# The early adaLN modulation product turned round: the condition becomes the stationary operand, weights stream in 512-column chunks, and the result is transposed back through an identity; `w_ada` is split into early and late layouts

A Trainium2 kernel in raw Bass, reviewed for correctness before it was run.

## The reference

~~~python
import jax, jax.numpy as jnp
from jax import lax
import numpy as np
D_MODEL = 2048
BATCH = 1
SEQ = 128
DEPTH = 1
DEC_BATCH = 1
DEC_SEQ = 512
PAST_LEN = 128
GRID_W = 64
D_A = 1024
H_B = 32
HEAD_DIM = 64
D_B = H_B * HEAD_DIM
LORA_W = 96
LORA_A = 96
LORA_G = 256
N_DIR = 2
PEER_HEADS = 8
N_KEYS = 128
N_EXPERTS = N_KEYS * N_KEYS
D_KEY = 256
HALF_KEY = D_KEY // 2
PEER_TOPK = 16
TOKEN_BLOCK = 128
RMS_EPS = 1e-6
GN_EPS = 64e-5
IN_WIDTHS = (D_A, D_A, D_A, D_B, D_B, D_B, LORA_W, LORA_W, LORA_A, LORA_A, LORA_G, D_MODEL, D_MODEL)
D_IN = 3 * D_A + 3 * D_B + 2 * LORA_W + 2 * LORA_A + LORA_G + 2 * D_MODEL
kernel_name = "hybrid_conv_rwkv7_peer_prefix_dit"
def _rmsnorm(x, g):
    xf = x.astype(jnp.float32)
    y = xf * lax.rsqrt(jnp.mean(xf * xf, axis=-1, keepdims=True) + RMS_EPS)
    return (y * g.astype(jnp.float32)).astype(x.dtype)
def _conv3(x, w, axis):
    n = x.shape[axis]
    pad = [(0, 0)] * x.ndim
    pad[axis] = (1, 1)
    xp = jnp.pad(x, pad)
    prev = lax.slice_in_dim(xp, 0, n, axis=axis)
    nxt = lax.slice_in_dim(xp, 2, n + 2, axis=axis)
    return w[0] * prev + w[1] * x + w[2] * nxt
def _short_conv(u_b, u_c, u_x, conv_w, w_out_a, rows):
    z = u_c * u_x
    if rows is None:
        zc = _conv3(z, conv_w, axis=1)
    else:
        b_, t_, ch = z.shape
        half = ch // 2
        zg = z.reshape(b_, rows, GRID_W, ch)
        zh = _conv3(zg[..., :half], conv_w[:, :half], axis=2)
        zv = _conv3(zg[..., half:], conv_w[:, half:], axis=1)
        zc = jnp.concatenate([zh, zv], axis=-1).reshape(b_, t_, ch)
    return (u_b * zc) @ w_out_a
def _wkv_scan(r, w, k, v, a_vec, b_vec, S0, reverse):
    def step(S, inp):
        r_t, w_t, k_t, v_t, a_t, b_t = inp
        sa = jnp.einsum('bhvk,bhk->bhv', S, a_t)
        S = S * w_t[:, :, None, :] + sa[..., None] * b_t[:, :, None, :] + v_t[..., None] * k_t[:, :, None, :]
        return S, jnp.einsum('bhvk,bhk->bhv', S, r_t)
    xs = tuple(jnp.moveaxis(t, 1, 0) for t in (r, w, k, v, a_vec, b_vec))
    S_fin, out = lax.scan(step, S0, xs, reverse=reverse)
    return jnp.moveaxis(out, 0, 1), S_fin
def _rwkv7(r, k, v, wd, ad, gd, S0, w0, w_up, a0, a_up, g_up, k_k, k_a, r_k, ln_g, ln_b, w_o):
    b_, t_, _ = r.shape
    heads = lambda t: t.reshape(b_, t_, H_B, HEAD_DIM)
    rh, kh, vh = heads(r), heads(k), heads(v)
    kk = (kh * k_k.reshape(H_B, HEAD_DIM)).astype(jnp.float32)
    kk = (kk * lax.rsqrt(jnp.sum(kk * kk, axis=-1, keepdims=True) + 1e-12)).astype(r.dtype)
    S0 = S0.astype(r.dtype)
    outs, bonus, finals = [], [], []
    for d in range(N_DIR):
        w_log = -jax.nn.softplus(-(w0[d] + jnp.tanh(wd[d]) @ w_up[d])) - 0.5
        decay = heads(jnp.exp(-jnp.exp(w_log)))
        a = heads(jax.nn.sigmoid(a0[d] + ad[d] @ a_up[d]))
        kd = kh * (1 + (a - 1) * k_a.reshape(H_B, HEAD_DIM))
        o, S_fin = _wkv_scan(rh, decay, kd, vh, -kk, kk * a, S0[:, d], reverse=(d == 1))
        outs.append(o)
        finals.append(S_fin)
        bonus.append(jnp.sum(rh * kd * r_k, axis=-1, keepdims=True) * vh)
    o = (outs[0] + outs[1]).astype(jnp.float32)
    mu = jnp.mean(o, axis=-1, keepdims=True)
    var = jnp.mean(jnp.square(o - mu), axis=-1, keepdims=True)
    o = ((o - mu) * lax.rsqrt(var + GN_EPS)).astype(r.dtype)
    o = o * ln_g.reshape(H_B, HEAD_DIM) + ln_b.reshape(H_B, HEAD_DIM)
    o = o + bonus[0] + bonus[1]
    g = jax.nn.sigmoid(gd) @ g_up
    y = (o.reshape(b_, t_, D_B) * g) @ w_o
    return y, jnp.stack(finals, axis=1)
def _peer(h, w_q, sub_keys, u_tab, v_tab):
    b_, t_, dm = h.shape
    hb = h.reshape(-1, TOKEN_BLOCK, dm)
    def block(hx):
        q = (hx @ w_q).reshape(TOKEN_BLOCK, PEER_HEADS, 2, HALF_KEY)
        s = jnp.einsum('thpd,phkd->thpk', q, sub_keys)
        s1, i1 = lax.top_k(s[:, :, 0], PEER_TOPK)
        s2, i2 = lax.top_k(s[:, :, 1], PEER_TOPK)
        cand = (s1[..., :, None] + s2[..., None, :]).reshape(TOKEN_BLOCK, PEER_HEADS, PEER_TOPK * PEER_TOPK)
        ids = (i1[..., :, None] * N_KEYS + i2[..., None, :]).reshape(TOKEN_BLOCK, PEER_HEADS, PEER_TOPK * PEER_TOPK)
        top_s, pos = lax.top_k(cand, PEER_TOPK)
        eid = jnp.take_along_axis(ids, pos, axis=-1)
        g = jax.nn.softmax(top_s.astype(jnp.float32), axis=-1).astype(hx.dtype)
        act = jax.nn.gelu(jnp.einsum('td,thkd->thk', hx, u_tab[eid]))
        return jnp.einsum('thk,thkd->td', g * act, v_tab[eid])
    return lax.map(block, hb).reshape(b_, t_, dm)
def _layer(x, mod, S0, rows, norm1_g, norm2_g, w_in, conv_w, w_out_a, w0, w_up, a0, a_up, g_up,
           k_k, k_a, r_k, ln_g, ln_b, w_o, w_mix, w_q, sub_keys, u_tab, v_tab):
    sh1, sc1, gt1, sh2, sc2, gt2 = jnp.split(mod, 6, axis=-1)
    h = _rmsnorm(x, norm1_g) * (1 + sc1) + sh1
    cuts = [int(i) for i in np.cumsum(IN_WIDTHS)[:-1]]
    (u_b, u_c, u_x, r, k, v, wd_f, wd_b, ad_f, ad_b, gd, gate_a, gate_b) = jnp.split(h @ w_in, cuts, axis=-1)
    y_a = _short_conv(u_b, u_c, u_x, conv_w, w_out_a, rows)
    y_b, S_fin = _rwkv7(r, k, v, (wd_f, wd_b), (ad_f, ad_b), gd, S0, w0, w_up, a0, a_up, g_up,
                        k_k, k_a, r_k, ln_g, ln_b, w_o)
    merged = jax.nn.sigmoid(gate_a) * y_a + jax.nn.sigmoid(gate_b) * y_b
    x = x + gt1 * (merged @ w_mix)
    h2 = _rmsnorm(x, norm2_g) * (1 + sc2) + sh2
    x = x + gt2 * _peer(h2, w_q, sub_keys, u_tab, v_tab)
    return x, S_fin
def setup_inputs(seed: int = 0) -> dict:
    key = jax.random.key(seed)
    ks = iter(jax.random.split(key, 32))
    nrm = lambda shape, s: jax.random.normal(next(ks), shape, jnp.float32) * s
    L = DEPTH
    return {
        "x_prompt": nrm((BATCH, SEQ, D_MODEL), 1.0),
        "x_sample": nrm((DEC_BATCH, DEC_SEQ, D_MODEL), 1.0),
        "state_rwkv": nrm((DEC_BATCH, L, N_DIR, H_B, HEAD_DIM, HEAD_DIM), 0.5),
        "c": nrm((DEC_BATCH, D_MODEL), 1.0),
        "c_ctx": nrm((D_MODEL,), 1.0),
        "w_ada": nrm((L, D_MODEL, 6 * D_MODEL), 0.5 * D_MODEL ** -0.5),
        "b_ada": nrm((L, 6 * D_MODEL), 0.01),
        "norm1_g": 1.0 + nrm((L, D_MODEL), 0.1),
        "norm2_g": 1.0 + nrm((L, D_MODEL), 0.1),
        "w_in": nrm((L, D_MODEL, D_IN), D_MODEL ** -0.5),
        "conv_w": nrm((L, 3, D_A), 0.5),
        "w_out_a": nrm((L, D_A, D_MODEL), D_A ** -0.5),
        "w0": nrm((L, N_DIR, D_B), 1.0),
        "w_up": nrm((L, N_DIR, LORA_W, D_B), 0.5 * LORA_W ** -0.5),
        "a0": nrm((L, N_DIR, D_B), 0.1),
        "a_up": nrm((L, N_DIR, LORA_A, D_B), 0.5 * LORA_A ** -0.5),
        "g_up": nrm((L, LORA_G, D_B), LORA_G ** -0.5),
        "k_k": 0.85 + nrm((L, D_B), 0.05),
        "k_a": 1.0 + nrm((L, D_B), 0.05),
        "r_k": nrm((L, H_B, HEAD_DIM), 0.1),
        "ln_g": 1.0 + nrm((L, D_B), 0.1),
        "ln_b": nrm((L, D_B), 0.01),
        "w_o": nrm((L, D_B, D_MODEL), D_B ** -0.5),
        "w_mix": nrm((L, D_MODEL, D_MODEL), D_MODEL ** -0.5),
        "w_q": nrm((L, D_MODEL, PEER_HEADS * D_KEY), D_MODEL ** -0.5),
        "sub_keys": nrm((L, 2, PEER_HEADS, N_KEYS, HALF_KEY), HALF_KEY ** -0.5),
        "u_tab": nrm((L, N_EXPERTS, D_MODEL), D_MODEL ** -0.5),
        "v_tab": nrm((L, N_EXPERTS, D_MODEL), 0.5),
        "final_g": 1.0 + nrm((D_MODEL,), 0.1),
    }
def reference(x_prompt, x_sample, state_rwkv, c, c_ctx, w_ada, b_ada, norm1_g, norm2_g, w_in, conv_w,
              w_out_a, w0, w_up, a0, a_up, g_up, k_k, k_a, r_k, ln_g, ln_b, w_o, w_mix, w_q, sub_keys,
              u_tab, v_tab, final_g):
    rows = x_sample.shape[1] // GRID_W
    xp, xs = x_prompt, x_sample
    new_states = []
    for l in range(DEPTH):
        lp = (norm1_g[l], norm2_g[l], w_in[l], conv_w[l], w_out_a[l], w0[l], w_up[l], a0[l], a_up[l],
              g_up[l], k_k[l], k_a[l], r_k[l], ln_g[l], ln_b[l], w_o[l], w_mix[l], w_q[l], sub_keys[l],
              u_tab[l], v_tab[l])
        mod_ctx = (jax.nn.silu(c_ctx) @ w_ada[l] + b_ada[l])[None, None, :]
        mod_lat = (jax.nn.silu(c) @ w_ada[l] + b_ada[l])[:, None, :]
        S0_ctx = jnp.zeros((xp.shape[0], N_DIR, H_B, HEAD_DIM, HEAD_DIM), xp.dtype)
        xp, S_ctx = _layer(xp, mod_ctx, S0_ctx, None, *lp)
        new_states.append(S_ctx)
        xs, _ = _layer(xs, mod_lat, state_rwkv[:, l], rows, *lp)
    y_prompt = _rmsnorm(xp, final_g)
    y_sample = _rmsnorm(xs, final_g)
    new_state_rwkv = jnp.stack(new_states, axis=1)
    return (y_prompt, y_sample, new_state_rwkv)
_drawn_inputs = setup_inputs
def setup_inputs(seed=0):
    import zlib
    import numpy as np
    out = dict(_drawn_inputs(seed))
    spreads = {}
    factors = {'state_rwkv': 8.0, 'b_ada': 2.871, 'k_k': 26.677, 'ln_g': 4.888, 'ln_b': 47.477}
    for name, (base, spread) in spreads.items():
        noise = np.random.default_rng([zlib.crc32(name.encode()), seed]).standard_normal(out[name].shape)
        drawn = base * np.exp(spread * noise) if base else spread * noise
        out[name] = __import__('jax').numpy.asarray(drawn.astype(out[name].dtype))
    for name, factor in factors.items():
        out[name] = (out[name] * factor).astype(out[name].dtype)
    return out
~~~

## The kernel before

This version passed the check below.

Parts that the change does not touch are left out, as marked.

~~~python
from contextlib import ExitStack
import numpy as np
import concourse.bass as bass
from concourse import mybir
F32 = mybir.dt.float32
F32R = mybir.dt.float32r
U32 = mybir.dt.uint32
ALU = mybir.AluOpType
ACT = mybir.ActivationFunctionType
AX = mybir.AxisListType
P = 128
D = 2048
KT = D // P
T_PROMPT, T_SAMPLE = 128, 512
NT = T_PROMPT + T_SAMPLE
NB = NT // P
HALF = NT // 2
GRID_W = 64
D_A = 1024
ZT = D_A // P
HEAD = 64
NJ = D // P
LORA = 96
PEER_HEADS = 8
N_KEYS = 128
TOPK = 16
UK = 8
MOD_EARLY = 3 * KT
E_TILES = N_KEYS
E_GROUP = 8
RMS_EPS, GN_EPS, KK_EPS = 1e-6, 64e-5, 1e-12
DECAY_RATE = float(np.exp(-0.5))
GROUPS = ((0, 0, T_PROMPT), (1, T_PROMPT, NT))
# ... lines 34 to 37 left out
class WeightStream:
    def __init__(self, nc, ctx, name, dram):
        self.dram = dram
        self.raw = ctx.enter_context(nc.sbuf_tensor(name + "_raw", [P, 2, UK * P], F32))
        self.hi = ctx.enter_context(nc.sbuf_tensor(name + "_hi", [P, 2, UK * P], F32R))
        self.lo = ctx.enter_context(nc.sbuf_tensor(name + "_lo", [P, 2, UK * P], F32R))
        self.loaded = [nc.alloc_semaphore(f"{name}_loaded{s}") for s in range(2)]
        self.hi_done = nc.alloc_semaphore(name + "_hi_done")
        self.lo_done = nc.alloc_semaphore(name + "_lo_done")
        self.used = nc.alloc_semaphore(name + "_used")
    def load(self, sync, r, slot):
        if not is_zero(r):
            sync.wait_ge(self.lo_done, 2 * r + slot - 1)
        sync.dma_start(self.raw[:, slot, :], row(self.dram, 2 * r + slot)).then_inc(self.loaded[slot], 16)
    def split_hi(self, act, r, slot):
        act.wait_ge(self.loaded[slot], 16 * r + 16)
        if not is_zero(r):
            act.wait_ge(self.used, 2 * r + slot - 1)
        act.activation(self.hi[:, slot, :], self.raw[:, slot, :], ACT.Copy).then_inc(self.hi_done, 1)
    def split_lo(self, dve, r, slot):
        dve.wait_ge(self.hi_done, 2 * r + slot + 1)
# ... lines 59 to 65 left out
            w_hi = self.hi[:, slot, k * P:(k + 1) * P]
            w_lo = self.lo[:, slot, k * P:(k + 1) * P]
            for n, (w, x) in enumerate(((w_hi, x_hi), (w_hi, x_lo), (w_lo, x_hi))):
                for a in range(2):
                    last = pe.matmul(out[:, a, 0:HALF], w, x[:, k0 + k, a * HALF:(a + 1) * HALF],
                                     start=(start and k == 0 and n == 0),
                                     stop=(stop and k == UK - 1 and n == 2))
        last.then_inc(self.used, 1)
def is_zero(i):
    return isinstance(i, int) and i == 0
def at(i):
    return slice(i, i + 1) if isinstance(i, int) else bass.ds(i, 1)
def row(dram, i):
    return dram[i]
def full_product(ws, pe, r, out, x_hi, x_lo):
    ws.products(pe, r, 0, out, x_hi, x_lo, 0, True, False)
    ws.products(pe, r, 1, out, x_hi, x_lo, UK, False, True)
def modulation(nc, io, mod, cond):
    M = MOD_EARLY
    with ExitStack() as ctx:
        sb = lambda name, shape: ctx.enter_context(nc.sbuf_tensor(name, shape, F32))
        sem = lambda name: nc.alloc_semaphore(name)
        ada = sb("ada", [P, 4, KT * P])
        sig = sb("cond_sig", [P, KT, 2])
        bias = sb("b_ada", [P, 6 * KT])
        ps = ctx.enter_context(nc.psum_tensor("mod_ps", [P, 2, 512], F32))
        small_loaded, sig_done = sem("m_small"), sem("m_sig")
        ada_loaded = [sem(f"m_ada{s}") for s in range(4)]
        cond_done, tile_done, mod_done = sem("m_cond"), sem("m_tile"), sem("m_done")
        block = ctx.enter_context(nc.Block())
        def load_tiles(queue, slots):
            for s in slots:
                queue.dma_start(ada[:, s, :], io["w_ada"][s]).then_inc(ada_loaded[s], 16)
            with queue.Fori(1, M // 4) as i:
                for s in slots:
                    queue.wait_ge(tile_done, 4 * i + s - 3)
                    queue.dma_start(ada[:, s, :], row(io["w_ada"], 4 * i + s)).then_inc(ada_loaded[s], 16)
        @block.sync
        def _(sync):
            sync.dma_start(cond[:], io["c_pair"]).then_inc(small_loaded, 16)
            sync.dma_start(bias[:], io["b_ada"]).then_inc(small_loaded, 16)
            load_tiles(sync, (0, 2))
        @block.scalar
        def _(act):
            act.wait_ge(small_loaded, 32)
            act.activation(sig[:], cond[:], ACT.Sigmoid).then_inc(sig_done, 1)
            load_tiles(act, (1, 3))
        @block.vector
        def _(dve):
            dve.wait_ge(small_loaded, 32)
            dve.wait_ge(sig_done, 1)
            dve.tensor_tensor(cond[:], cond[:], sig[:], ALU.mult).then_inc(cond_done, 1)
            with dve.Fori(0, M // 8) as i:
                for half in range(2):
                    dve.wait_ge(tile_done, 8 * i + 4 * half + 4)
                    dve.tensor_tensor(mod[:, bass.ds(8 * i + 4 * half, 4), :],
                                      ps[:, half, 0:8].rearrange("p (m g) -> p m g", g=2),
                                      bias[:, bass.ds(8 * i + 4 * half, 4), None].to_broadcast((P, 4, 2)),
                                      ALU.add).then_inc(mod_done, 1)
        @block.tensor
        def _(pe):
            def body(i, first):
                for s in range(8):
                    if s % 4 == 0 and not first:
                        pe.wait_ge(mod_done, 2 * i + s // 4 - 1)
                    pe.wait_ge(ada_loaded[s % 4], 32 * i + 16 * (s // 4) + 16)
                    for k in range(KT):
                        last = pe.matmul(ps[:, s // 4, 2 * (s % 4):2 * (s % 4) + 2],
                                         ada[:, s % 4, k * P:(k + 1) * P], cond[:, k, :],
                                         start=(k == 0), stop=(k == KT - 1))
                    last.then_inc(tile_done, 1)
            pe.wait_ge(cond_done, 1)
            body(0, True)
            with pe.Fori(1, M // 8) as i:
                body(i, False)
def norm(nc, io, name, x, gain, scale, shift, out_hi=None, out_lo=None, x_dram=None, out_dram=None):
    with ExitStack() as ctx:
        sb = lambda n, shape: ctx.enter_context(nc.sbuf_tensor(name + n, shape, F32))
        sem = lambda n: nc.alloc_semaphore(name + n)
        ones, g, amp, eps = sb("ones", [P, P]), sb("gain", [P, KT]), sb("amp", [P, KT, 2]), sb("eps", [P, 3])
        sq, rstd, out = sb("sq", [P, 2, NT]), sb("rstd", [P, NT]), sb("out", [P, 2, NT])
        ps = ctx.enter_context(nc.psum_tensor(name + "ps", [P, 2, 512], F32))
        loaded, squared, summed, rooted = (sem(s) for s in ("ld", "sq_d", "sum", "root"))
        x_loaded = [sem(f"xld{n}") for n in range(KT // 4)]
        amp_done, rstd_done, scaled, shifted, hi_done, lo_done, *stored = (
            sem(s) for s in ("amp_d", "rstd_d", "scaled", "shift", "hi_d", "lo_d", "stored0", "stored1"))
        block = ctx.enter_context(nc.Block())
        @block.sync
        def _(sync):
            sync.dma_start(g[:], gain).then_inc(loaded, 16)
            sync.dma_start(ones[:], io["ones"]).then_inc(loaded, 16)
            sync.dma_start(eps[:], io["eps"]).then_inc(loaded, 16)
            if x_dram is not None:
# ... lines 159 to 167 left out
        def _(act):
# ... lines 169 to 176 left out
            act.activation(halves(rstd[:]), ps[:, :, 0:HALF], ACT.Sqrt, scale=1.0 / D,
                           bias=eps[:, 0:1]).then_inc(rooted, 1)
            if out_hi is not None:
                for k in range(KT):
                    act.wait_ge(shifted, 2 * (k + 1))
                    act.activation(out_hi[:, k, :], out[:, k % 2, :], ACT.Copy).then_inc(hi_done, 1)
        @block.tensor
        def _(pe):
# ... lines 185 to 196 left out
        def _(dve):
            dve.wait_ge(loaded, 48)
            if scale is not None:
                dve.tensor_scalar(amp[:], scale, 1.0, None, ALU.add).then_inc(amp_done, 1)
                dve.wait_ge(amp_done, 1)
                dve.tensor_tensor(amp[:], amp[:], g[:, :, None].to_broadcast((P, KT, 2)),
# ... lines 203 to 207 left out
            for k in range(KT):
# ... lines 209 to 220 left out
                for col, t0, t1 in GROUPS:
                    dve.tensor_scalar(out[:, k % 2, t0:t1], out[:, k % 2, t0:t1], amp[:, k, col:col + 1],
                                      shift[:, k, col:col + 1], ALU.mult, ALU.add).then_inc(shifted, 1)
                if k >= 1:
                    split_lo(dve, k - 1)
# ... lines 226 to 233 left out
def conv_branch(nc, io, h_hi, h_lo, z_hi, z_lo):
    with ExitStack() as ctx:
        sb = lambda n, shape: ctx.enter_context(nc.sbuf_tensor(n, shape, F32))
        sem = lambda n: nc.alloc_semaphore(n)
        ws = WeightStream(nc, ctx, "wa", io["w_conv"])
        ps = ctx.enter_context(nc.psum_tensor("a_ps", [P, 3, 2, 512], F32))
# ... lines 240 to 259 left out
        def _(act):
            def body(j, first, last):
                for s in range(3):
# ... lines 263 to 265 left out
                    if s == 0:
                        act.wait_ge(ws.used, 6 * j + 2)
                        if not first:
                            act.wait_ge(z_done, j)
                        act.activation(halves(c[:]), ps[:, 0, :, 0:HALF], ACT.Copy).then_inc(c_copied, 1)
                act.wait_ge(conv_done, CONV_STEPS * j + CONV_STEPS)
                act.activation(z_hi[:, at(j), :], zc[:, None, :], ACT.Copy).then_inc(hi_done, 1)
            for slot in range(2):
                ws.split_hi(act, 0, slot)
# ... lines 275 to 319 left out
CONV_STEPS = 6
# ... lines 321 to 331 left out
def gates(nc, io, h_hi, h_lo, z_hi, z_lo):
    with ExitStack() as ctx:
        sb = lambda n, shape: ctx.enter_context(nc.sbuf_tensor(n, shape, F32))
        sem = lambda n: nc.alloc_semaphore(n)
        ws = WeightStream(nc, ctx, "wg", io["w_gates"])
        ya_ps = ctx.enter_context(nc.psum_tensor("g_ya", [P, 2, 2, 512], F32))
        gate_ps = ctx.enter_context(nc.psum_tensor("g_ps", [P, 2, 2, 512], F32))
        sig, out_a = sb("g_sig", [P, 4, NT]), sb("g_a", [P, 2, NT])
        sig_done, prod_done, stored_a, stored_b = sem("g_sig_d"), sem("g_prod"), sem("g_sta"), sem("g_stb")
        R = 5
        N = KT // 2
# ... lines 343 to 347 left out
        def _(pe):
            def body(i, first):
# ... lines 350 to 353 left out
                for n in range(4):
                    if n >= 2 or not first:
                        pe.wait_ge(sig_done, 4 * i + n - 1)
                    full_product(ws, pe, R * i + 1 + n, gate_ps[:, n % 2], h_hi, h_lo)
            body(0, True)
# ... lines 359 to 361 left out
        def _(act):
            def epilogue(i, n):
# ... lines 364 to 366 left out
                act.activation(halves(sig[:, n - 1, :]), gate_ps[:, (n - 1) % 2, :, 0:HALF], ACT.Sigmoid
                               ).then_inc(sig_done, 1)
                if n in (2, 4):
                    s = n // 2 - 1
                    act.wait_ge(sig_done, 4 * i + n)
                    act.dma_start(row(io["gate_b"], 2 * i + s), sig[:, n - 1, :]).then_inc(stored_b, 16)
                    act.wait_ge(prod_done, 2 * i + s + 1)
                    act.dma_start(row(io["gated_a"], 2 * i + s), out_a[:, s, :]).then_inc(stored_a, 16)
            def body(i, first, last):
                if not first:
# ... lines 377 to 392 left out
        def _(dve):
            def body(i, first, last):
                if not first:
                    dve.wait_ge(stored_a, 32 * i)
                for n in range(R):
# ... lines 398 to 400 left out
                    if n in (2, 4):
                        s = n // 2 - 1
                        dve.wait_ge(sig_done, 4 * i + 2 * s + 1)
                        dve.tensor_tensor(halves(out_a[:, s, :]), halves(sig[:, 2 * s, :]),
                                          ya_ps[:, s, :, 0:HALF], ALU.mult).then_inc(prod_done, 1)
# ... lines 406 to 411 left out
def project_to_dram(nc, io, name, dram, count, out_dram, x_hi, x_lo, funcs=None, late=None):
    with ExitStack() as ctx:
        sem = lambda n: nc.alloc_semaphore(name + n)
        ws = WeightStream(nc, ctx, name + "_w", dram)
        ps = ctx.enter_context(nc.psum_tensor(name + "_ps", [P, 2, 2, 512], F32))
        out = ctx.enter_context(nc.sbuf_tensor(name + "_out", [P, 2, NT], F32))
        copied, stored = sem("_copied"), [sem(f"_stored{s}") for s in range(2)]
        N = count // 2
        if late:
            mod, cond = late
            assert count == 6 * KT - MOD_EARLY
            ada = ctx.enter_context(nc.sbuf_tensor(name + "_ada", [P, 2, KT * P], F32))
            bias = ctx.enter_context(nc.sbuf_tensor(name + "_b_ada", [P, 6 * KT], F32))
            mod_ps = ctx.enter_context(nc.psum_tensor(name + "_mod_ps", [P, 2, 512], F32))
            bias_loaded, ada_loaded = sem("_bias"), [sem(f"_ada{s}") for s in range(2)]
            tile_done, mod_done = sem("_mod_tile"), sem("_mod_done")
        block = ctx.enter_context(nc.Block())
        @block.sync
        def _(sync):
            def body(i, first):
                for s in range(2):
                    for slot in range(2):
                        ws.load(sync, 2 * i + s, slot)
                    if late:
                        if not first:
                            sync.wait_ge(tile_done, 2 * i + s - 1)
                        sync.dma_start(ada[:, s, :], row(io["w_ada"], MOD_EARLY + 2 * i + s)
                                       ).then_inc(ada_loaded[s], 16)
            if late:
                sync.dma_start(bias[:], io["b_ada"]).then_inc(bias_loaded, 16)
            body(0, True)
            with sync.Fori(1, N) as i:
                body(i, False)
        @block.tensor
        def _(pe):
            def body(i, first):
                for s in range(2):
                    if not first:
                        pe.wait_ge(copied, 2 * i + s - 1)
                    full_product(ws, pe, 2 * i + s, ps[:, s], x_hi, x_lo)
                    if late:
                        pe.wait_ge(ada_loaded[s], 16 * i + 16)
                        if not first:
                            pe.wait_ge(mod_done, 2 * i + s - 1)
                        for k in range(KT):
                            last = pe.matmul(mod_ps[:, s, 0:2], ada[:, s, k * P:(k + 1) * P], cond[:, k, :],
                                             start=(k == 0), stop=(k == KT - 1))
                        last.then_inc(tile_done, 1)
            body(0, True)
            with pe.Fori(1, N) as i:
                body(i, False)
        def act_body(act, i, first, last, func):
            for s in range(2):
# ... lines 465 to 468 left out
                if not first:
                    act.wait_ge(stored[s], 16 * i)
                act.activation(halves(out[:, s, :]), ps[:, s, :, 0:HALF], func).then_inc(copied, 1)
                act.wait_ge(copied, 2 * i + s + 1)
                act.dma_start(row(out_dram, 2 * i + s), out[:, s, :]).then_inc(stored[s], 16)
        @block.scalar
        def _(act):
# ... lines 476 to 488 left out
        def _(dve):
            for slot in range(2):
                ws.split_lo(dve, 0, slot)
            def body(i, last):
                for s in range(2):
# ... lines 494 to 497 left out
                    if late:
                        dve.wait_ge(tile_done, r + 1)
                        m = at(MOD_EARLY + r)
                        dve.tensor_tensor(mod[:, m, :], mod_ps[:, s:s + 1, 0:2],
                                          bias[:, m, None].to_broadcast((P, 1, 2)), ALU.add).then_inc(mod_done, 1)
            if late:
                dve.wait_ge(bias_loaded, 16)
# ... lines 505 to 507 left out
def rwkv(nc, io):
    C = 64
    NC = NT // C
    LEVELS = 6
    NL = (LEVELS - 1) * NB
    STEPS_S = T_SAMPLE // C
    with ExitStack() as ctx:
        def sb(name, *shape, dt=F32):
            return ctx.enter_context(nc.sbuf_tensor("r_" + name, [P, *shape], dt))
        def sem(name):
            return nc.alloc_semaphore("r_" + name)
# ... lines 519 to 541 left out
        aux = ctx.enter_context(nc.psum_tensor("r_aux", [P, 2, 512], F32))
        bank = ctx.enter_context(nc.psum_tensor("r_bank", [P, 6, 4, P], F32))
# ... lines 544 to 569 left out
        STEPS = 16
# ... lines 571 to 603 left out
        def prepare_act(act, k, j, jh, b, first):
# ... lines 605 to 611 left out
            if k == 4:
                act.wait_ge(aux_done["gate"], j + 1)
                act.activation(halves(gate[:, b, :]), aux[:, :, 0:HALF], ACT.Copy).then_inc(low_read, 1)
            if k == 6:
                act.wait_ge(aux_done["ss"], j + 1)
                if not first:
                    act.wait_ge(ops_done, 2 * j)
                act.activation(halves(t2[:]), aux[:, :, 0:HALF], ACT.Sqrt, bias=eps[:, 2:3]).then_inc(kk_root, 1)
            if k in (8, 12):
                d = (k - 8) // 4
# ... lines 622 to 629 left out
        def prepare_dve(dve, k, j, jh, b, first):
# ... lines 631 to 644 left out
            if k in (7, 11):
                d = (k - 7) // 4
                dve.wait_ge(low_read, 5 * j + 3)
                if not (first and d == 0):
                    dve.wait_ge(exps, 8 * j + 4 * d)
                dve.tensor_tensor_scan(ps_[:], keep[:], sg[:, d, :], 0.0, ALU.mult, ALU.add).then_inc(cum, 1)
                dve.wait_ge(cum, 2 * j + d + 1)
                dve.tensor_scalar(th[:, d, :, None], chunks(ps_[:])[:, :, C - 1:C], 0.5, None, ALU.mult
# ... lines 653 to 680 left out
            if k == 15:
                dve.tensor_tensor(t1[:], kd[:, 0, :], kd[:, 1, :], ALU.add).then_inc(kd_sum, 1)
                dve.wait_ge(kd_sum, j + 1)
                dve.tensor_tensor(rk[:], rk[:], t1[:], ALU.mult).then_inc(rk_done, 1)
# ... lines 685 to 688 left out
        SSTEP = 2 * STEPS_S
# ... lines 690 to 701 left out
        KINDS = 6
# ... lines 703 to 863 left out
        def chunk_act(act, j, b, first, last_pair, prep):
            act.wait_ge(aux_done["vtok"], j + 1)
            act.activation(v_tok[:, 0:4, :], aux[:, 0, :].rearrange("p (c t) -> p c t", c=4), ACT.Copy)
            act.activation(v_tok[:, 4, :], aux[:, 1, 0:P], ACT.Copy).then_inc(vtok_done, 1)
            for c in range(NB):
                act.wait_ge(prod_out, KINDS * (NB * j + c + 1))
                act.activation(b_k_tok[:, c], bank[:, 5], ACT.Copy).then_inc(bktok_done, 1)
            for n in range(NL):
                act.wait_ge(t_out, NL * j + n + 1)
                if n >= 2:
                    act.wait_ge(d_out, NL * j + n - 1)
                act.activation(mx[:, n % 2], bank[:, n % 2], ACT.Copy).then_inc(t_read, 1)
                prep(n)
            copy = lambda dst, src: act.activation(dst, src, ACT.Copy)
# ... lines 878 to 885 left out
            act.activation(o[:, 0:4 * P], bank[:, 3].rearrange("p c t -> p (c t)"), ACT.Copy)
            act.activation(o[:, 4 * P:NT], bank[:, 4, 0, :], ACT.Copy).then_inc(o_read, 1)
            act.wait_ge(aux_done["var"], j + 1)
            act.activation(halves(t2b[:]), aux[:, :, 0:HALF], ACT.Sqrt, scale=1.0 / HEAD, bias=eps[:, 1:2]
                           ).then_inc(root2, 1)
        def chunk_pool(pool, j, b, first):
            level = lambda l: by_unit(masks[:, l])
            units4 = lambda t: t.rearrange("p (d h) n -> p d h n", d=2)
            for c in range(NB):
                pool.wait_ge(prod_read, 5 * (NB * j + c + 1))
                pool.tensor_tensor(x[:, c], x[:, c], ident[:, None, :].to_broadcast((P, 4, P)), ALU.add).then_inc(x_init, 1)
                pool.tensor_tensor(units4(x_t[:, c]), units4(m_t[:, c]), level(0), ALU.mult).then_inc(xt_half, 1)
                pool.wait_ge(xt_half, NB * j + c + 1)
                pool.tensor_tensor(x_t[:, c], x_t[:, c], ident[:, None, :].to_broadcast((P, 4, P)), ALU.add).then_inc(x_init, 1)
                if c < 2:
                    first_masks(pool, j, c, first)
# ... lines 902 to 909 left out
        def chunk_dve(dve, j, b, first, last_pair, prep):
            if first:
                dve.memset(s_in[:], 0.0).then_inc(zeroed, 1)
                dve.wait_ge(zeroed, 3)
            units4 = lambda t: t.rearrange("p (d h) n -> p d h n", d=2)
            for c in range(NB):
# ... lines 916 to 920 left out
            for n in range(NL):
                c = n % NB
                dve.wait_ge(d_out, NL * j + n + 1)
                if n >= NL - NB:
                    dve.tensor_tensor(x_t[:, c], x_t[:, c], bank[:, 3 + 2 * (n % 2)], ALU.add).then_inc(x_add, 2)
                    prep(n)
                    continue
                for t, k in ((x, 2), (x_t, 3)):
                    dve.tensor_tensor(t[:, c], t[:, c], bank[:, k + 2 * (n % 2)], ALU.add).then_inc(x_add, 1)
                prep(n)
            for d in range(2):
# ... lines 932 to 971 left out
            dve.wait_ge(norm_done, 4 * j + 2)
            dve.tensor_scalar(cen[:], cen[:], param(j, 8), param(j, 9), ALU.mult, ALU.add).then_inc(norm_done, 1)
            dve.wait_ge(norm_done, 4 * j + 3)
            dve.tensor_tensor(cen[:], cen[:], bonus[:, b, :], ALU.add).then_inc(norm_done, 1)
# ... lines 976 to 1040 left out
def split_y(nc, io, y_hi, y_lo):
    with ExitStack() as ctx:
        raw = ctx.enter_context(nc.sbuf_tensor("y_raw", [P, 4, NT], F32))
        loaded = [nc.alloc_semaphore(f"y_loaded{s}") for s in range(4)]
        hi_done, lo_done = nc.alloc_semaphore("y_hi_done"), nc.alloc_semaphore("y_lo_done")
# ... lines 1046 to 1063 left out
def merge(nc, io, y_hi, y_lo, m_hi, m_lo):
    with ExitStack() as ctx:
        sb = lambda n: ctx.enter_context(nc.sbuf_tensor("mg_" + n, [P, 2, NT], F32))
        sem = lambda n: nc.alloc_semaphore("mg_" + n)
        ws = WeightStream(nc, ctx, "wo", io["w_o"])
        ps = ctx.enter_context(nc.psum_tensor("mg_ps", [P, 2, 2, 512], F32))
        gated_a, gate_b = sb("a"), sb("b")
        loaded, gated, summed, hi_done, lo_done = ([sem("l0"), sem("l1")], sem("gated"), sem("sum"), sem("hi"), sem("lo"))
        N = KT // 2
# ... lines 1073 to 1097 left out
        def _(act):
            def body(i, last):
                for s in range(2):
# ... lines 1101 to 1103 left out
                    act.wait_ge(summed, 2 * i + s + 1)
                    act.activation(m_hi[:, at(2 * i + s), :], gate_b[:, s:s + 1, :], ACT.Copy).then_inc(hi_done, 1)
            for slot in range(2):
                ws.split_hi(act, 0, slot)
# ... lines 1108 to 1111 left out
        def _(dve):
# ... lines 1113 to 1131 left out
            body(N - 1, True)
def add_gated(dve, x, ps, gate):
    for (g, bank, t0, t1) in ((0, 0, 0, T_PROMPT), (1, 0, T_PROMPT, HALF), (1, 1, HALF, NT)):
        last = dve.scalar_tensor_tensor(x[:, t0:t1], ps[:, bank, t0 - bank * HALF:t1 - bank * HALF], gate(g),
                                        x[:, t0:t1], ALU.mult, ALU.add)
    return last
def mix(nc, io, m_hi, m_lo, gate1):
    with ExitStack() as ctx:
        sem = lambda n: nc.alloc_semaphore("mx_" + n)
        ws = WeightStream(nc, ctx, "wm", io["w_mix"])
        ps = ctx.enter_context(nc.psum_tensor("mx_ps", [P, 2, 2, 512], F32))
        x = ctx.enter_context(nc.sbuf_tensor("mx_x", [P, 2, NT], F32))
        loaded, added, stored = [sem("l0"), sem("l1")], sem("added"), [sem("st0"), sem("st1")]
        N = KT // 2
        block = ctx.enter_context(nc.Block())
        @block.sync
        def _(sync):
            def body(i, first):
                for s in range(2):
                    for slot in range(2):
                        ws.load(sync, 2 * i + s, slot)
                    if not first:
                        sync.wait_ge(stored[s], 16 * i)
                    sync.dma_start(x[:, s, :], row(io["x"], 2 * i + s)).then_inc(loaded[s], 16)
            body(0, True)
            with sync.Fori(1, N) as i:
# ... lines 1158 to 1169 left out
        def _(act):
            def body(i, last):
                for s in range(2):
# ... lines 1173 to 1175 left out
                    act.wait_ge(added, 2 * i + s + 1)
                    act.dma_start(row(io["x1"], 2 * i + s), x[:, s, :]).then_inc(stored[s], 16)
            for slot in range(2):
                ws.split_hi(act, 0, slot)
# ... lines 1180 to 1185 left out
        def _(dve):
            def body(i, last):
                for s in range(2):
# ... lines 1189 to 1193 left out
                    gate = lambda g: gate1[:, at(2 * i + s), g:g + 1].rearrange("p a n -> p (a n)")
                    add_gated(dve, x[:, s, :], ps[:, s], gate).then_inc(added, 1)
            for slot in range(2):
                ws.split_lo(dve, 0, slot)
# ... lines 1198 to 1200 left out
def top_experts(nc, io, h_hi, h_lo, picks):
    H = PEER_HEADS
    LOWEST = -3.4e38
    with ExitStack() as ctx:
        sb = lambda n, *shape, dt=F32: ctx.enter_context(nc.sbuf_tensor("t_" + n, [P, *shape], dt))
        sem = lambda n: nc.alloc_semaphore("t_" + n)
# ... lines 1207 to 1216 left out
        q_ps = ctx.enter_context(nc.psum_tensor("t_q_ps", [P, 2, 2, 512], F32))
        s_ps = ctx.enter_context(nc.psum_tensor("t_s_ps", [P, 2, 1024], F32))
# ... lines 1219 to 1247 left out
        def _(act):
            def body(i, first, last):
                for half in range(2):
# ... lines 1251 to 1255 left out
                    if not first:
                        act.wait_ge(scored, r - 1)
                    act.activation(halves(q[:, half, :]), q_ps[:, half, :, 0:HALF], ACT.Copy).then_inc(q_copied, 1)
                    act.wait_ge(scored, r + 1)
                    if not first:
# ... lines 1261 to 1279 left out
        def _(dve):
            STEPS = 20
# ... lines 1282 to 1356 left out
def gate_matrix(nc, io, picks):
    SET = 4
    SETS = 4
    HB = P // 2
    BODIES = HB // (SET * SETS)
    with ExitStack() as ctx:
        sb = lambda n, *shape: ctx.enter_context(nc.sbuf_tensor("gm_" + n, [P, *shape], F32))
        sem = lambda n: nc.alloc_semaphore("gm_" + n)
# ... lines 1365 to 1368 left out
        ps = ctx.enter_context(nc.psum_tensor("gm_ps", [P, SETS, SET, P], F32))
        t_ps = ctx.enter_context(nc.psum_tensor("gm_t_ps", [P, 4, 4, P], F32))
# ... lines 1371 to 1398 left out
        def _(sync):
            sync.dma_start(iota[:], io["iota"]).then_inc(const_loaded, 16)
            sync.dma_start(ident[:], io["ident"]).then_inc(const_loaded, 16)
            def store(blk, half):
                sync.wait_ge(copied, SETS * BODIES * (2 * blk + half + 1))
                sync.dma_start(row(io["peer_gates"], 2 * blk + half), dense[:, half]).then_inc(stored[half], 16)
            for half in range(2):
                store(0, half)
# ... lines 1407 to 1434 left out
        def _(pe):
            pe.wait_ge(const_loaded, 32)
            for n in range(3 * NB):
                last = pe.transpose(t_ps[:, n // 4, n % 4, :], picks[:, n].rearrange("p h k -> p (h k)"), ident[:])
            last.then_inc(turned, 1)
            def body(q, s, t0, half, t, first):
                pe.wait_ge(weighed, q + 1)
                if not first:
                    pe.wait_ge(copied, q - SETS + 1)
                for n in range(SET):
                    last = pe.matmul(ps[:, s, n, :], hot[:, s, 0, n, :], hot[:, s, 1, n, :], start=True, stop=True)
# ... lines 1446 to 1448 left out
        def _(act):
            act.wait_ge(turned, 1)
            flat = picks_t[:].rearrange("p m t -> p (m t)")
            for n in range(4):
# ... lines 1453 to 1458 left out
            def body(q, s, t0, half, t, first):
                act.wait_ge(dense_done, q + 1)
                act.activation(dense[:, half, :, token_set(t)].rearrange("p i t -> p t i"), ps[:, s], ACT.Copy
                               ).then_inc(copied, 1)
            run(act, body, begin)
def experts(nc, io, h_hi, h_lo, x1, gate2):
    GROUPS_E = E_TILES // E_GROUP
    U = E_GROUP
    R = U + KT // 2
    QUAD = 4
    HB = P // 2
    with ExitStack() as ctx:
        sb = lambda n, *shape, dt=F32: ctx.enter_context(nc.sbuf_tensor("e_" + n, [P, *shape], dt))
        sem = lambda n: nc.alloc_semaphore("e_" + n)
# ... lines 1473 to 1476 left out
        u_ps = ctx.enter_context(nc.psum_tensor("e_u_ps", [P, 2, 2, 512], F32))
        v_ps = ctx.enter_context(nc.psum_tensor("e_v_ps", [P, 2, 2, 512], F32))
# ... lines 1479 to 1487 left out
        def _(sync):
            by_i1 = io["peer_gates"].rearrange("c p i t -> p c i t")
            def load_gates(g, half):
                i2 = E_GROUP * g + QUAD * half
                sync.dma_start(gates[:, half], by_i1[:, :, slice(i2, i2 + QUAD) if isinstance(i2, int)
                                                     else bass.ds(i2, QUAD), :]).then_inc(gates_loaded[half], 16)
            def body(g, first, last):
                if first:
# ... lines 1496 to 1523 left out
        def _(act):
            def body(g, first, last):
# ... lines 1526 to 1528 left out
                for r in range(R):
# ... lines 1530 to 1532 left out
                    if r < U:
# ... lines 1534 to 1538 left out
                        act.wait_ge(gated, U * g + r + 1)
                        act.activation(a_hi[:, r, :], gelu[:, r % 2, :], ACT.Copy).then_inc(hi_done, 1)
            run(act, body)
        @block.vector
# ... lines 1543 to 1570 left out
def program(nc, io):
    with ExitStack() as outer:
        mod = outer.enter_context(nc.sbuf_tensor("mod", [P, 6 * KT, 2], F32))
        tiles = lambda q: mod[:, q * KT:(q + 1) * KT, :]
        shift1, scale1, gate1, shift2, scale2, gate2 = (tiles(q) for q in range(6))
        cond = outer.enter_context(nc.sbuf_tensor("cond", [P, KT, 2], F32))
        phase(modulation, nc, io, mod, cond)
        with ExitStack() as ctx:
            h_hi = ctx.enter_context(nc.sbuf_tensor("h_hi", [P, KT, NT], F32R))
            h_lo = ctx.enter_context(nc.sbuf_tensor("h_lo", [P, KT, NT], F32R))
            with nc.sbuf_tensor("x_in", [P, KT, NT], F32) as x:
                phase(norm, nc, io, "n1_", x, io["norm1_g"], scale1, shift1, h_hi, h_lo, x_dram=io["x"])
            with (nc.sbuf_tensor("z_hi", [P, ZT, NT], F32R) as z_hi,
                  nc.sbuf_tensor("z_lo", [P, ZT, NT], F32R) as z_lo):
# ... lines 1585 to 1591 left out
        with ExitStack() as ctx:
            m_hi = ctx.enter_context(nc.sbuf_tensor("m_hi", [P, KT, NT], F32R))
            m_lo = ctx.enter_context(nc.sbuf_tensor("m_lo", [P, KT, NT], F32R))
            with (nc.sbuf_tensor("y_hi", [P, KT, NT], F32R) as y_hi,
                  nc.sbuf_tensor("y_lo", [P, KT, NT], F32R) as y_lo):
# ... lines 1597 to 1599 left out
        x1 = outer.enter_context(nc.sbuf_tensor("x1", [P, KT, NT], F32))
        peer(nc, io, x1, scale2, shift2, gate2)
        phase(norm, nc, io, "nf_", x1, io["final_g"], None, None, out_dram=io["y"])
def peer(nc, io, x1, scale2, shift2, gate2):
    with (nc.sbuf_tensor("h2_hi", [P, KT, NT], F32R) as h_hi,
          nc.sbuf_tensor("h2_lo", [P, KT, NT], F32R) as h_lo):
        phase(norm, nc, io, "n2_", x1, io["norm2_g"], scale2, shift2, h_hi, h_lo, x_dram=io["x1"])
        with nc.sbuf_tensor("picks", [P, 3 * NB, PEER_HEADS, TOPK], F32) as picks:
            phase(top_experts, nc, io, h_hi, h_lo, picks)
            phase(gate_matrix, nc, io, picks)
        phase(experts, nc, io, h_hi, h_lo, x1, gate2)
def column_tiles(w, k=P):
    K, N = w.shape
    return w.reshape(K // P, P, N // k, k).transpose(2, 1, 0, 3)
def units(t):
    n, p, k, m = t.shape
    return t.reshape(n, p, k // UK, UK * m).transpose(0, 2, 1, 3).reshape(-1, P, UK * P)
def by_channel(v):
    return np.moveaxis(v.reshape(*v.shape[:-1], -1, P), (-1, -2), (0, 1))
def layout(x_prompt, x_sample, state_rwkv, c, c_ctx, w_ada, b_ada, norm1_g, norm2_g, w_in, conv_w,
           w_out_a, w0, w_up, a0, a_up, g_up, k_k, k_a, r_k, ln_g, ln_b, w_o, w_mix, w_q, sub_keys,
           u_tab, v_tab, final_g):
    f = {}
    f["x"] = np.concatenate([x_prompt[0], x_sample[0]]).T.reshape(KT, P, NT)
    f["c_pair"] = by_channel(np.stack([c_ctx, c[0]])).copy()
    f["w_ada"] = column_tiles(w_ada[0]).reshape(6 * KT, P, KT * P)
    f["b_ada"] = by_channel(b_ada[0])
    f["norm1_g"], f["norm2_g"], f["final_g"] = by_channel(norm1_g[0]), by_channel(norm2_g[0]), by_channel(final_g)
    w = w_in[0]
    cuts = np.cumsum([0, D_A, D_A, D_A, D, D, D, LORA, LORA, LORA, LORA, 2 * P, D, D])
    part = [w[:, a:b] for a, b in zip(cuts[:-1], cuts[1:])]
    ub, uc, ux, r, k, v = (units(column_tiles(t)).reshape(-1, 2, P, UK * P) for t in part[:6])
    f["w_conv"] = np.stack([uc, ux, ub], 1).reshape(-1, P, UK * P)
    f["w_rkv"] = np.stack([r, k, v], 1).reshape(-1, P, UK * P)
    ga, gb = (units(column_tiles(t)).reshape(KT // 2, 2, 2, P, UK * P) for t in part[11:13])
    woa = units(column_tiles(w_out_a[0])).reshape(KT // 2, 2, P, UK * P)
    f["w_gates"] = np.concatenate([woa, ga[:, 0], gb[:, 0], ga[:, 1], gb[:, 1]], 1).reshape(-1, P, UK * P)
    lora = [np.pad(t, ((0, 0), (0, P - LORA))) for t in part[6:10]] + [part[10]]
    f["w_lora"] = units(column_tiles(np.concatenate(lora, 1)))
    f["conv_w"] = by_channel(conv_w[0])
    f["ones"] = np.ones((P, P), np.float32)
    f["eps"] = np.tile(np.array([RMS_EPS, GN_EPS, KK_EPS], np.float32), (P, 1))
    i = np.arange(P)
    level = lambda l, rows_late: (((i[:, None] >> (l + 1)) == (i[None] >> (l + 1)))
# ... lines 1644 to 1652 left out
    f["r_keep"] = np.tile((np.arange(NT) % 64 != 0).astype(np.float32), (P, 1))
# ... lines 1654 to 1660 left out
    f["iota"] = np.tile(np.arange(P, dtype=np.float32), (P, 1))
    G = E_TILES // E_GROUP
# ... lines 1663 to 1667 left out
SCRATCH = {"gate_b": (KT, P, NT), "gated_a": (KT, P, NT), "lora": (6, P, NT), "rkv": (3 * NJ, P, NT), "y_b": (NJ, P, NT),
           "x1": (KT, P, NT), "peer_gates": (2 * NB, P, N_KEYS, P // 2)}
OUTPUTS = {"y": (KT, P, NT), "new_state": (NJ, P, 2, HEAD)}
def kernel(**inputs):
# ... lines 1672 to 1675 left out
    io = {n: nc.dram_tensor("in_" + n, a.shape, mybir.dt.from_np(a.dtype), kind="ExternalInput").ap()
          for n, a in arrays.items()}
    for n, shape in SCRATCH.items():
        io[n] = nc.dram_tensor("s_" + n, shape, F32, kind="Internal").ap()
    for n, shape in OUTPUTS.items():
        io[n] = nc.dram_tensor("out_" + n, shape, F32, kind="ExternalOutput").ap()
# ... lines 1682 to 1688 left out
~~~

## The change

The early modulation used 768 small matmuls, each loading a 128×128 weight tile to stream two columns. The new version holds the zero-padded condition stationary and streams `w_ada` as 512-column moving operands, four k-tiles per DMA part. Each finished chunk is copied to SBUF, and its first two rows are turned into per-channel columns by a matmul against `ident[:, 0:2]`, after which the bias is added. PE overlaps the turn of one chunk with the sums of the next, and the late half of `w_ada` keeps its old tile layout under its own name.

~~~diff
--- before.py
+++ after.py
@@ -80,65 +80,102 @@
 def full_product(ws, pe, r, out, x_hi, x_lo):
     ws.products(pe, r, 0, out, x_hi, x_lo, 0, True, False)
     ws.products(pe, r, 1, out, x_hi, x_lo, UK, False, True)
 def modulation(nc, io, mod, cond):
-    M = MOD_EARLY
+    CHUNK, PARTS = 512, 4
+    N = MOD_EARLY * P // CHUNK
+    TILES = CHUNK // P
+    KP = KT // PARTS
     with ExitStack() as ctx:
-        sb = lambda name, shape: ctx.enter_context(nc.sbuf_tensor(name, shape, F32))
+        sb = lambda name, *shape: ctx.enter_context(nc.sbuf_tensor(name, [P, *shape], F32))
         sem = lambda name: nc.alloc_semaphore(name)
-        ada = sb("ada", [P, 4, KT * P])
-        sig = sb("cond_sig", [P, KT, 2])
-        bias = sb("b_ada", [P, 6 * KT])
-        ps = ctx.enter_context(nc.psum_tensor("mod_ps", [P, 2, 512], F32))
-        small_loaded, sig_done = sem("m_small"), sem("m_sig")
-        ada_loaded = [sem(f"m_ada{s}") for s in range(4)]
-        cond_done, tile_done, mod_done = sem("m_cond"), sem("m_tile"), sem("m_done")
+        ada = sb("ada", PARTS, KP * CHUNK)
+        sig, padded, ident = sb("cond_sig", KT, 2), sb("cond_padded", KT, P), sb("m_ident", P)
+        bias, sums = sb("b_ada", 6 * KT), sb("m_sums", 2, CHUNK)
+        ps = ctx.enter_context(nc.psum_tensor("mod_ps", [P, 2, CHUNK], F32))
+        turned_ps = ctx.enter_context(nc.psum_tensor("mod_turned", [P, 2, CHUNK], F32))
+        small_loaded, sig_done, zeroed = sem("m_small"), sem("m_sig"), sem("m_zeroed")
+        ada_loaded = [sem(f"m_ada{s}") for s in range(PARTS)]
+        cond_done, part_done, copied, turned, mod_done = (
+            sem("m_cond"), sem("m_part"), sem("m_copied"), sem("m_turned"), sem("m_done"))
         block = ctx.enter_context(nc.Block())
-        def load_tiles(queue, slots):
+        def load_parts(queue, slots):
             for s in slots:
-                queue.dma_start(ada[:, s, :], io["w_ada"][s]).then_inc(ada_loaded[s], 16)
-            with queue.Fori(1, M // 4) as i:
+                queue.dma_start(ada[:, s, :], io["w_ada_early"][s]).then_inc(ada_loaded[s], 16)
+            with queue.Fori(1, N) as i:
                 for s in slots:
-                    queue.wait_ge(tile_done, 4 * i + s - 3)
-                    queue.dma_start(ada[:, s, :], row(io["w_ada"], 4 * i + s)).then_inc(ada_loaded[s], 16)
+                    queue.wait_ge(part_done, PARTS * i + s - 3)
+                    queue.dma_start(ada[:, s, :], row(io["w_ada_early"], PARTS * i + s)).then_inc(ada_loaded[s], 16)
         @block.sync
         def _(sync):
             sync.dma_start(cond[:], io["c_pair"]).then_inc(small_loaded, 16)
             sync.dma_start(bias[:], io["b_ada"]).then_inc(small_loaded, 16)
-            load_tiles(sync, (0, 2))
+            sync.dma_start(ident[:], io["ident"]).then_inc(small_loaded, 16)
+            load_parts(sync, range(PARTS))
         @block.scalar
         def _(act):
-            act.wait_ge(small_loaded, 32)
+            act.wait_ge(small_loaded, 48)
             act.activation(sig[:], cond[:], ACT.Sigmoid).then_inc(sig_done, 1)
-            load_tiles(act, (1, 3))
+            def body(i, bank, first):
+                act.wait_ge(part_done, PARTS * i + PARTS)
+                if not first:
+                    act.wait_ge(turned, i - 1)
+                act.activation(sums[:, bank, :], ps[:, bank, :], ACT.Copy).then_inc(copied, 1)
+            for i in range(2):
+                body(i, i, True)
+            with act.Fori(1, N // 2) as i:
+                for bank in range(2):
+                    body(2 * i + bank, bank, False)
         @block.vector
         def _(dve):
-            dve.wait_ge(small_loaded, 32)
+            dve.memset(padded[:], 0.0).then_inc(zeroed, 1)
+            dve.wait_ge(small_loaded, 48)
             dve.wait_ge(sig_done, 1)
             dve.tensor_tensor(cond[:], cond[:], sig[:], ALU.mult).then_inc(cond_done, 1)
-            with dve.Fori(0, M // 8) as i:
-                for half in range(2):
-                    dve.wait_ge(tile_done, 8 * i + 4 * half + 4)
-                    dve.tensor_tensor(mod[:, bass.ds(8 * i + 4 * half, 4), :],
-                                      ps[:, half, 0:8].rearrange("p (m g) -> p m g", g=2),
-                                      bias[:, bass.ds(8 * i + 4 * half, 4), None].to_broadcast((P, 4, 2)),
-                                      ALU.add).then_inc(mod_done, 1)
+            dve.wait_ge(cond_done, 1)
+            dve.wait_ge(zeroed, 1)
+            dve.tensor_copy(padded[:, :, 0:2], cond[:]).then_inc(cond_done, 1)
+            with dve.Fori(0, N // 2) as i:
+                for bank in range(2):
+                    c = 2 * i + bank
+                    dve.wait_ge(turned, c + 1)
+                    tiles = bass.ds(TILES * c, TILES)
+                    dve.tensor_tensor(mod[:, tiles, :],
+                                      turned_ps[:, bank, 0:2 * TILES].rearrange("p (m g) -> p m g", g=2),
+                                      bias[:, tiles, None].to_broadcast((P, TILES, 2)), ALU.add).then_inc(mod_done, 1)
         @block.tensor
         def _(pe):
-            def body(i, first):
-                for s in range(8):
-                    if s % 4 == 0 and not first:
-                        pe.wait_ge(mod_done, 2 * i + s // 4 - 1)
-                    pe.wait_ge(ada_loaded[s % 4], 32 * i + 16 * (s // 4) + 16)
-                    for k in range(KT):
-                        last = pe.matmul(ps[:, s // 4, 2 * (s % 4):2 * (s % 4) + 2],
-                                         ada[:, s % 4, k * P:(k + 1) * P], cond[:, k, :],
-                                         start=(k == 0), stop=(k == KT - 1))
-                    last.then_inc(tile_done, 1)
-            pe.wait_ge(cond_done, 1)
-            body(0, True)
-            with pe.Fori(1, M // 8) as i:
-                body(i, False)
+            def sums_of(i, bank, first):
+                if not first:
+                    pe.wait_ge(copied, i - 1)
+                for s in range(PARTS):
+                    pe.wait_ge(ada_loaded[s], 16 * i + 16)
+                    for k in range(KP):
+                        last = pe.matmul(ps[:, bank, :], padded[:, KP * s + k, :], ada[:, s, k * CHUNK:(k + 1) * CHUNK],
+                                         start=(s == 0 and k == 0), stop=(s == PARTS - 1 and k == KP - 1))
+                    last.then_inc(part_done, 1)
+            def turn(i, bank, first):
+                pe.wait_ge(copied, i + 1)
+                if not first:
+                    pe.wait_ge(mod_done, i - 1)
+                for m in range(TILES):
+                    last = pe.matmul(turned_ps[:, bank, 2 * m:2 * m + 2], sums[:, bank, m * P:(m + 1) * P],
+                                     ident[:, 0:2], start=True, stop=True)
+                last.then_inc(turned, 1)
+            pe.wait_ge(cond_done, 2)
+            sums_of(0, 0, True)
+            sums_of(1, 1, True)
+            turn(0, 0, True)
+            sums_of(2, 0, False)
+            turn(1, 1, True)
+            with pe.Fori(1, N // 2 - 1) as i:
+                sums_of(2 * i + 1, 1, False)
+                turn(2 * i, 0, False)
+                sums_of(2 * i + 2, 0, False)
+                turn(2 * i + 1, 1, False)
+            sums_of(N - 1, 1, False)
+            turn(N - 2, 0, False)
+            turn(N - 1, 1, False)
 def norm(nc, io, name, x, gain, scale, shift, out_hi=None, out_lo=None, x_dram=None, out_dram=None):
     with ExitStack() as ctx:
         sb = lambda n, shape: ctx.enter_context(nc.sbuf_tensor(name + n, shape, F32))
         sem = lambda n: nc.alloc_semaphore(name + n)
@@ -434,9 +471,9 @@
                         ws.load(sync, 2 * i + s, slot)
                     if late:
                         if not first:
                             sync.wait_ge(tile_done, 2 * i + s - 1)
-                        sync.dma_start(ada[:, s, :], row(io["w_ada"], MOD_EARLY + 2 * i + s)
+                        sync.dma_start(ada[:, s, :], row(io["w_ada_late"], 2 * i + s)
                                        ).then_inc(ada_loaded[s], 16)
             if late:
                 sync.dma_start(bias[:], io["b_ada"]).then_inc(bias_loaded, 16)
             body(0, True)
@@ -1621,9 +1658,11 @@
            u_tab, v_tab, final_g):
     f = {}
     f["x"] = np.concatenate([x_prompt[0], x_sample[0]]).T.reshape(KT, P, NT)
     f["c_pair"] = by_channel(np.stack([c_ctx, c[0]])).copy()
-    f["w_ada"] = column_tiles(w_ada[0]).reshape(6 * KT, P, KT * P)
+    early, late = w_ada[0][:, :MOD_EARLY * P], w_ada[0][:, MOD_EARLY * P:]
+    f["w_ada_early"] = column_tiles(early, 512).reshape(-1, P, 4, KT // 4 * 512).transpose(0, 2, 1, 3).reshape(-1, P, KT // 4 * 512)
+    f["w_ada_late"] = column_tiles(late).reshape(-1, P, KT * P)
     f["b_ada"] = by_channel(b_ada[0])
     f["norm1_g"], f["norm2_g"], f["final_g"] = by_channel(norm1_g[0]), by_channel(norm2_g[0]), by_channel(final_g)
     w = w_in[0]
     cuts = np.cumsum([0, D_A, D_A, D_A, D, D, D, LORA, LORA, LORA, LORA, 2 * P, D, D])
~~~

## The check

The check is the build for the chip, then a run in the instruction-level simulator with its race detector on. The run must end, and the outputs must be finite and agree with the reference within bounds. The ways it can end:

A. it passes
B. a data race: two accesses to the same memory (SBUF, PSUM or DRAM) that nothing orders, a PSUM bank conflict among them
C. a semaphore race: a wait that different increments can meet, or an increment or clear that is not ordered with a wait and can change what the wait sees
D. deadlock or hang: instructions wait on each other for ever, whether the build finds the cycle, the simulator stops, or the run times out
E. NaN or inf turns up in an output or on the way
F. wrong values: finite, but they differ from the reference by more than the check allows
G. a read of memory that was never written or still holds another tile's data, or an access out of bounds
H. the build refuses the kernel: no space, an operand or instruction that the hardware rules do not allow, or a check of the builder such as low-precision accumulation
I. the chip stops the program with an error

## The review, before the run

Constants: `N` = 48·128/512 = 12 chunks, `TILES` = 4, `KP` = 4.

**Layout.** `column_tiles(early, 512)` gives (12, 128, 16, 512). Reshaped to (12, 128, 4, 2048), transposed and flattened, it becomes (48, 128, 2048). Row `PARTS * i + s` therefore holds k-tiles 4s to 4s+3 of chunk i. PE pairs `padded[:, KP * s + k, :]` with `ada[:, s, k * CHUNK:(k + 1) * CHUNK]`, the same k-tile. `w_ada_late` has 48 rows of [128, 2048], indexed `2 * i + s` over 24 trips, and still feeds `mod` from `MOD_EARLY`.

**Orientation.** The Trainium skill's TensorE page defines a matmul as lhsT.T @ rhs. Hence `ps[g, col]` holds the products in rows 0 and 1 and zeros below. The turn gives out[p, g] = `sums[g, m*128+p]`, which lands in tile `TILES * c + m`, the index used for `mod` and `bias`. The `(m g)` rearrange matches columns `2 * m:2 * m + 2`.

**`ada` slots.** The reload of part s for chunk i waits for `PARTS * i + s - 3`, which is 4(i−1)+s+1, exactly the previous use of that slot. PE waits for `16 * i + 16` on a semaphore per slot. Each slot has one DMA in flight, so no partial count from another load can satisfy the wait.

**`ps` banks.** ACT reads chunk i after `part_done` reaches 4i+4. PE reuses the bank after `copied` reaches i−1, meaning chunk i−2 has been copied. Each chunk is one 16-matmul group, with `start` only on the first and no other matmul in that bank meanwhile.

**`sums` slots.** ACT overwrites after `turned` reaches i−1, so turn(i−2) is finished. PE reads after `copied` reaches i+1.

**`turned_ps` banks.** PE overwrites after `mod_done` reaches i−1. DVE reads after `turned` reaches c+1. The four single-matmul groups use disjoint columns, so clearing written-bits harms no partial sum. All eight columns that DVE reads are written.

**PE schedule and deadlock.** The prologue does sums 0, 1, turn 0, sums 2, turn 1. `Fori(1, 5)` does sums 3, turn 2, sums 4, turn 3, and so on to sums 9, turn 8, sums 10, turn 9. The tail does sums 11, turn 10, turn 11. Every chunk is summed and turned once. ACT covers 0, 1 and then 2–11; DVE covers 0–11. For turn(2), ACT's copy of chunk 2 needs `turned` ≥ 1, issued before sums 2; `mod_done` ≥ 1 needs only turn 0. No wait depends on something later in its own PE stream.

**Start-up.** DVE zeroes `padded`, waits for `zeroed` and `cond_done` ≥ 1, then copies the condition in. The wait for `cond_done` ≥ 1 matters because the skill's VectorE page says program order alone does not make a same-engine read-after-write safe. PE waits for `cond_done` ≥ 2, which covers both the memset and the copy. PE has no direct wait on the `ident` load, but DVE waited for `small_loaded` ≥ 48 before either `cond_done` increment. The order is therefore transitive, and all three DMAs must have landed. `cond` is overwritten only after `sig_done`.

**Space and rules.** `ada` stays at 32 KiB per partition; `padded` adds 8 KiB and `sums` 4 KiB. PSUM uses four banks. A 512-column fp32 output fills exactly one bank, the limit on the skill's PSUM page. The DVE add has one PSUM input.

**Numerics.** All operands remain fp32. Padding contributes zeros and the identity selects values. Only rounding order can move, far below what a bounded comparison should notice unless a top-k near-tie flips.

**Least trust.** The three-deep PE software pipeline with its first flags deserves the least trust, followed by the three extra semaphores, since the body of `phase` is not shown. The counts above close the pipeline. Per-phase release of semaphores is assumed, and three more should fit.

Chances: A 92%, B 2%, C 1%, D 1%, E 0.5%, F 1.5%, G 0.5%, H 1.4%, I 0.1%.

Forecast: A

## The result

The version passed the check.

## Why

The pass rests on three chains of waits, one index mapping and the zero padding. The only result shown for this version is the single pass; no run with a wait removed is shown, so every slip described here is not run.

**Weight slots.** Four slots are reloaded while PE works. The wait `queue.wait_ge(part_done, PARTS * i + s - 3)` asks for 4(i−1)+s+1 increments. These cover the parts up to and including the last use of slot s. PE increments `part_done` once per part, on the last of four matmuls. For i = 1, s = 0 the wait is 1, the first part of chunk 0. A constant of 4 in place of 3 would let the load overwrite a part PE is still reading, which is a race. Each slot has its own `ada_loaded[s]` with one DMA in flight, so `16 * i + 16` always means that the whole part has landed.

**The three-deep PE pipeline.** There are 12 chunks and two banks or slots at each stage.
- `pe.wait_ge(copied, i - 1)` before the sums of chunk i means ACT has copied chunk i−2, the previous holder of that `ps` bank.
- `act.wait_ge(turned, i - 1)` means chunk i−2 has left `sums`.
- `pe.wait_ge(mod_done, i - 1)` means DVE has read chunk i−2 out of `turned_ps`.

The code order on PE is sums 0, 1, turn 0, sums 2, turn 1, then for each loop trip sums 2i+1, turn 2i, sums 2i+2, turn 2i+1, then a tail. `pe.Fori(1, N // 2 - 1)` runs i = 1 to 4, ending at sums 10 and turn 9; the tail adds sums 11 and turns 10 and 11. Each chunk appears once in each role. Before ACT can copy chunk i it needs turn i−2, which PE issues ahead of sums i, so no wait points forward. If sums 3 were placed before turn 1, PE would not stop: sums 3 needs only the copy of chunk 1. The danger starts with sums 5 placed before turn 1: sums 5 needs the copy of chunk 3, which waits for turn 1, still behind in the PE stream.

**The padding.** ACT copies all 128 rows of `ps`, and the turn contracts over all 128 partitions of `sums` against `ident[:, 0:2]`. Rows 2 to 127 are multiplied by zero, but zero times NaN is NaN. Because `padded` has 128 columns, zeroed by `dve.memset(padded[:], 0.0)`, every row of `ps` is written and finite. With only the two condition columns as the stationary operand, rows 2 to 127 would be unwritten and the simulator would refuse them.

**Start-up.** The memset and the copy, both on DVE, write some of the same bytes of `padded`. `dve.wait_ge(zeroed, 1)` orders them. PE waits for `cond_done` at 2, which only the copy can complete. That also orders PE behind the `ident` load, because DVE first waited for `small_loaded` at 48, the sum of all three DMAs.

**Layout.** The result of `column_tiles(early, 512)` is reshaped into four k-groups per chunk, so row `PARTS * i + s` holds k-tiles 4s to 4s+3. PE pairs these with `padded[:, KP * s + k, :]`. Without the `transpose(0, 2, 1, 3)` the rows would have the same shape but wrong contents, giving finite wrong values. `w_ada_late` starts at zero, and its reader dropped `MOD_EARLY` from the row while DVE kept it in `m = at(MOD_EARLY + r)`.

The evidence gives no error margin, and the body of `phase` is among the lines not printed.

## On a chip

A simulator pass leaves open how the chip's fp32 matmul rounds in the new order and in the additional identity pass, and no timing is shown. It also leaves open any chip-only condition on the PSUM banks, although the waits keep PE and its readers in different banks; the skill's PSUM page says a collision there is reported as an error rather than stalled.

## The review in hindsight

The forecast was right. The deciding step was counting all twelve chunks through `sums_of`, `turn`, ACT and DVE, including the loop's last trip and the tail, and matching each `i - 1` to the release of chunk i−2. It also found the transitive order for `ident`, which PE never waits on directly.

One point was passed over lightly. "Padding contributes zeros and the identity selects values" treats the padding as arithmetic. It is also what makes the whole-bank copy legal and keeps NaN out of the turn, since both touch all 128 partitions. The review had the facts for this but did not state the dependence.

Its claim that three more semaphores should fit was marked as an assumption about `phase`, which is fair: the counts are nine before and twelve after, and the pass agrees with it.

## What to carry to other kernels

When a matmul's operands are swapped, rework three things together: the host layout of the streamed operand, the number of rows the result has, and what every later reader touches. A selection by matmul against an identity contracts over every partition of the operands it is given, so rows in them that it discards must still be written and finite. In a software pipeline written with a prologue, a loop and a tail, list every chunk in each role and check that each wait on a reused bank or slot is for at least the count at which its previous holder is released, and that no wait points forward.
